# A change to a kernel

A Trainium2 kernel in raw Bass for eight cores. Each change is traced through the code before it is run; then its result is given, and at the end why.

## The inputs

From the reference program:

~~~python
D_MODEL = 1024
BATCH = 1
SEQ = 2048
DEPTH = 1
GRID_W = 64
CTX_LEN = 256
N_HEADS = 8
HEAD_DIM = 64
D_ATTN = N_HEADS * HEAD_DIM
D_HYENA = 512
HYENA_ORDER = 2
FILTER_HIDDEN = 64
POS_BANDS = 16
POS_FEATS = 1 + 2 * POS_BANDS
DECAY_TARGET = 1e-2
DECAY_FAST_PCT = 0.3
DECAY_SLOW_PCT = 1.5
D_FF = 2816
CONV_WIDTH = 3
WIN_ROWS = 8
WIN_COLS = 16
ROPE_BASE = 10000.0
RMS_EPS = 1e-6
N_BRANCHES = 2
N_MOD = 6
D_IN = 3 * D_ATTN + (HYENA_ORDER + 1) * D_HYENA + N_BRANCHES * D_MODEL
kernel_name = 'hybrid_na_hyena_convffn_dit_block'
~~~

The reference program's inputs, by name, type and shape, before any split over the cores:

~~~text
x: float32 [1, 2048, 1024]
c: float32 [1, 1024]
ctx: float32 [1, 256, 1024]
c_ctx: float32 [1024]
w_mod: float32 [1, 1024, 6144]
b_mod: float32 [1, 6144]
norm_mix_pre: float32 [1, 1024]
norm_mix_post: float32 [1, 1024]
norm_ffn_pre: float32 [1, 1024]
norm_ffn_post: float32 [1, 1024]
w_in: float32 [1, 1024, 5120]
b_in: float32 [1, 5120]
na_rpb: float32 [1, 8, 15, 31]
hy_conv_w: float32 [1, 3, 1536]
hy_conv_b: float32 [1, 1536]
hy_filt_w1: float32 [1, 33, 64]
hy_filt_b1: float32 [1, 64]
hy_filt_w2: float32 [1, 64, 64]
hy_filt_b2: float32 [1, 64]
hy_filt_w3: float32 [1, 64, 1024]
hy_filt_b3: float32 [1, 1024]
hy_sin_freq: float32 [1, 2, 64]
hy_decay: float32 [1, 2, 512]
hy_skip: float32 [1, 512]
w_o_na: float32 [1, 512, 1024]
w_o_hy: float32 [1, 512, 1024]
w_out: float32 [1, 1024, 1024]
ffn_w_up: float32 [1, 1024, 5632]
ffn_conv_w: float32 [1, 3, 5632]
ffn_conv_b: float32 [1, 5632]
ffn_w_down: float32 [1, 2816, 1024]
~~~

## The kernel

This version passes the check below. Parts that the changes do not touch are left out, as marked.

~~~python
from contextlib import ExitStack
import concourse.bass as bass
import numpy as np
from concourse import mybir
F32 = mybir.dt.float32
F32R = mybir.dt.float32r
ALU = mybir.AluOpType
ACT = mybir.ActivationFunctionType
AX = mybir.AxisListType
ds = bass.ds
P = 128
BANK = 512
CORES = 8
D_MODEL, SEQ, CTX = 1024, 2048, 256
KD = D_MODEL // P
N_HEADS, HEAD_DIM, GRID_W = 8, 64, 64
ROWS = SEQ // GRID_W
D_ATTN, D_HYENA, D_FF = 512, 512, 2816
KH = D_HYENA // P
# ... lines 20 to 26 left out
REACH = OWN + 4
SLOTS, OWN_SLOT = 13, 5
WIN = SLOTS * GRID_W
HALF_WIN = WIN // 2
# ... lines 31 to 34 left out
CXT = CTX // P
WT = (WIN - GRID_W) // P
KEY_TILES = CXT + WT + 1
Q0, K0, V0, U0, X00, GATE0, IN_CHUNKS = 0, 4, 8, 12, 20, 24, 40
# ... lines 39 to 42 left out
BLOCKS = SEQ // BLK
HALVES = BLOCKS + 1
# ... lines 45 to 63 left out
def scope(nc, ctx, tag):
    sems = []
    def sb(name, shape, dt=F32):
        return ctx.enter_context(nc.sbuf_tensor(f"{tag}_{name}", shape, dt))
    def ps(name, shape):
        return ctx.enter_context(nc.psum_tensor(f"{tag}_{name}", shape, F32))
    def sem(name):
        s = ctx.enter_context(nc.semaphore(f"{tag}_{name}"))
        sems.append(s)
        return s
    sb.tag = tag
# ... lines 75 to 88 left out
def setup_phase(nc, core):
    d = core.d
    with ExitStack() as ctx:
        sb, ps, sem, sems = scope(nc, ctx, "setup")
# ... lines 93 to 101 left out
def filter_phase(nc, core):
    d, vec, col = core.d, core.vec, core.norm_col
    half, quarter = SEQ, SEQ // 2
# ... lines 105 to 112 left out
    GROUPS, PER = MOD1 * P // BANK, BANK // P
    WM, XL, KABS, LAG, SQ = 4, 3, 4, 3, 4
    with ExitStack() as ctx:
        sb, ps, sem, sems = scope(nc, ctx, "filt")
        z, w1, w2 = sb("z", [2 * FEATS, half]), sb("w1", [2 * FEATS, P]), sb("w2", [P, P])
        w3 = sb("w3", [P, 2 * D_HYENA])
        sines = sb("sines", [P, 2, half])
        hid = sb("hid", [P, 4])
        decay = sb("decay", [P, 2, D_HYENA])
# ... lines 122 to 124 left out
        h1, h2, turns = (core.u[:, 1 + n, 0:half] for n in range(3))
# ... lines 126 to 128 left out
        dec = sb("dec", [P, 4, D_HYENA])
        kc = sb("kc", [P, 2, 2, D_HYENA])
        kabs = sb("kabs", [P, KABS, D_HYENA])
        ksel = sb("ksel", [P, 2, D_HYENA])
        knext = sb("knext", [1, D_HYENA])
        ksum = sb("ksum", [P, D_HYENA])
        sq, xsum = sb("sq", [P, SQ, BANK]), sb("xsum", [P, BANK])
        xl = sb("xl", [P, XL, WIN + CTX])
        rs, diag = sb("rs", [P, PER]), core.diag_first
        ps_h = ps("ps_h", [P, half])
# ... lines 139 to 141 left out
        x_in = [sem(f"x_in{h}") for h in range(2)]
# ... lines 143 to 162 left out
        block_ctx = ExitStack()
        block = block_ctx.enter_context(nc.Block())
        @block.sync
        def _(sp):
# ... lines 167 to 177 left out
            def load_local(k):
                if k >= XL:
                    sp.wait_ge(xl_used, k - XL + 1)
                sp.dma_start(xl[:, k % XL, 0:WIN], d["xw"][k]).then_inc(xl_in[k % XL], 16)
                sp.dma_start(xl[:, k % XL, WIN:], d["ctx"][k]).then_inc(xl_in[k % XL], 16)
            def load_tokens(g):
                for h in range(2):
                    half_k = slice(KD // 2 * h, KD // 2 * h + KD // 2)
                    sp.dma_start(core.x_group[:, g, half_k, :], d["x"][half_k, :, ds(BANK * g, BANK)].rearrange("k p t -> p k t")).then_inc(x_in[h], 16)
# ... lines 187 to 201 left out
            for h in range(2):
                sp.wait_ge(x_in[h], 16)
# ... lines 204 to 207 left out
            for c in range(FIRST):
                sp.dma_start(core.first_weights(c), d["w_in"][U0 + c]).then_inc(next_x, 16)
            for h in range(2):
                sp.wait_ge(x_in[h], 32)
# ... lines 212 to 229 left out
        def _(pe):
# ... lines 231 to 248 left out
            def tile(n):
# ... lines 250 to 258 left out
                nc.tensor.matmul(ps_h[:, ds(BANK * (n % 4), BANK)], sines[:, s, ds(P * t, P)], w3[:, ds(D_HYENA * s, D_HYENA)],
# ... lines 260 to 268 left out
            def local_squares(k):
                pe.wait_ge(xl_sq, k + 1)
                for row, lo, n in ((0, 0, HALF_WIN), (32, HALF_WIN, HALF_WIN), (64, WIN, CTX)):
# ... lines 272 to 299 left out
        def _(act):
            def square(k):
                if k % (KD // 2) == 0:
                    act.wait_ge(x_in[k // (KD // 2)], 16)
# ... lines 304 to 341 left out
            def magnitudes(n):
# ... lines 343 to 345 left out
                nc.scalar.activation(kabs[:, n % KABS, :], kc[:, n // 2 % 2, n % 2, :], ACT.Abs).then_inc(kabs_done, 1)
            def store(t):
                if t < 2:
                    for s in range(2):
                        act.wait_ge(kc_done, 2 * t + s + 1)
                        act.dma_start(d["kc"][BLOCKS * (1 - s), t], kc[:, t % 2, s, :]).then_inc(kc_stored[t % 2], 16)
                    return
                act.wait_ge(sel_done, t - 1)
                act.dma_start(d["kc"][t // 2, t % 2], ksel[:, t % 2, :]).then_inc(kc_stored[t % 2], 16)
# ... lines 355 to 379 left out
        def _(dve):
# ... lines 381 to 415 left out
            for t in range(N_T):
                r, b = t // 2, t % 2
                for s in range(2):
# ... lines 419 to 438 left out
                    nc.vector.tensor_tensor(kc[:, b, s, :], ps_h[:, ds(BANK * (n % 4), BANK)], dec[:, n % 4, :], ALU.mult).then_inc(kc_done, 1)
# ... lines 440 to 443 left out
                nc.vector.tensor_scalar(ksel[:, b, :], kc[:, b, 0, :], sel0(r), None, ALU.mult).then_inc(part, 1)
                if t == 2:
                    nc.vector.tensor_scalar(knext[:, :], kc[0:1, b, 0, :], sel1(r)[0:1, :], None, ALU.mult).then_inc(part, 1)
                dve.wait_ge(part, t if t > 2 else 2)
                if t == 2:
                    nc.vector.scalar_tensor_tensor(knext[:, :], kc[0:1, b, 1, :], sel0(r)[0:1, :], knext[:, :], ALU.mult, ALU.add)
                nc.vector.scalar_tensor_tensor(ksel[:, b, :], kc[:, b, 1, :], sel1(r), ksel[:, b, :], ALU.mult, ALU.add).then_inc(sel_done, 1)
            dve.wait_ge(xl_used, KD)
            nc.vector.tensor_scalar(core.rs[0:64, 0:HALF_WIN], ps_n[0:64, 0:HALF_WIN], RMS_EPS, None, ALU.add)
            nc.vector.tensor_scalar(core.rs[64:96, 0:CTX], ps_n[64:96, 0:CTX], RMS_EPS, None, ALU.add).then_inc(eps_added, 1)
# ... lines 454 to 465 left out
def hyena_input_phase(nc, core):
    d, vec, u, x_group = core.d, core.vec, core.u, core.x_group
    CHUNKS = 2 * KH
    GROUPS, PER = SEQ // BANK, BANK // P
    SLOTS_X, BANKS, OUTER = 14, 6, 2
    SQ_AT, MEAN_AT, SPREAD_AT = (0, 1, 2, 3), 4, 5
    with ExitStack() as ctx:
        sb, ps, sem, sems = scope(nc, ctx, "hyin")
        act_hi, act_lo = sb("act_hi", [P, SLOTS_X, BANK], F32R), sb("act_lo", [P, SLOTS_X, BANK], F32R)
        ring = Ring(nc, sb, sem, CHUNKS, FIRST)
# ... lines 476 to 481 left out
        x_in = [[sem(f"x_in{g}_{k}") for k in range(KD)] for g in range(2, GROUPS)]
# ... lines 483 to 485 left out
        mm_done, centre, carried, conv_step, conv_done, u_done, padded, own_step, own_rs_done = (
            sem(n) for n in ("mm_done", "centre", "carried", "conv_step", "conv_done", "u_done", "padded", "own_step", "own_rs_done"))
        block_ctx = ExitStack()
# ... lines 489 to 505 left out
        def _(sp):
            for g in range(2, GROUPS):
                for k in range(KD):
                    sp.wait_ge(act_lo_done, KD * (g - 2) + k + 1)
                    sp.dma_start(x_group[:, g % 2, k, :], d["x"][k][:, ds(BANK * g, BANK)]).then_inc(x_in[g - 2][k], 16)
        @block.gpsimd
        def _(pool):
            pool.memset(all_ones[:, :], 1.0).then_inc(ones_set, 1)
            for c in range(FIRST):
                ring.split_lo(pool, c, core.first_weights(c))
# ... lines 516 to 567 left out
        def _(act):
# ... lines 569 to 573 left out
            def square(g, k):
                if g >= 2:
                    act.wait_ge(x_in[g - 2][k], 16)
# ... lines 577 to 586 left out
            ring.split_hi(act, 0, core.first_weights(0))
            for k in range(KD):
                high(0, k)
                if k + 1 < FIRST:
                    ring.split_hi(act, k + 1, core.first_weights(k + 1))
# ... lines 592 to 613 left out
        def _(dve):
# ... lines 615 to 628 left out
            made, last_of = [0], {}
            def own_tokens(q, g):
                own = core.u_own[:, q, :]
                for j in range(2 * g - 1 if g else 0, 2 * g + 1):
                    part, mine = u[:, q, ds(BLK * j, LOCAL)], core.corec[:, OWN_BLK + j:OWN_BLK + j + 1]
                    if j == 0:
                        nc.vector.tensor_scalar(own, part, mine, None, ALU.mult).then_inc(own_step, 1)
                    else:
                        dve.wait_ge(own_step, last_of[q])
                        nc.vector.scalar_tensor_tensor(own, part, mine, own, ALU.mult, ALU.add).then_inc(own_step, 1)
                    made[0] += 1
                    last_of[q] = made[0]
# ... lines 641 to 696 left out
                    dve.wait_ge(spread, g + 2)
                    for k in range(KD):
                        scale(g + 1, k)
                    for k in range(KD):
                        low(g + 1, k)
            nc.vector.reciprocal(core.rs[:, :], core.rs[:, :]).then_inc(own_rs_done, 1)
            dve.wait_ge(own_rs_done, 1)
        block_ctx.close()
        clear(nc, sems)
def hyena_phase(nc, core):
    d, vec, u = core.d, core.vec, core.u
    W2 = 2 * D_HYENA
    PAIRS = 2
    NQ = REACH
    WQ, QB = 2, 2
    columns = [("x0", n) for n in range(KH)] + [("gate", n) for n in range(2 * KD)]
    with ExitStack() as ctx:
        sb, ps, sem, sems = scope(nc, ctx, "hy")
# ... lines 715 to 724 stand in the diff
        prod = sb("prod", [P, 2, 4, W2])
        total = sb("total", [P, FT, D_HYENA])
        corr = sb("corr", [BLOCKS, D_HYENA])
        u_own = core.u_own
        x_own, w_own = sb("x_own", [P, KD, NQ]), sb("w_own", [P, WQ, KD, P])
        pick, col = sb("pick", [P, 2, P]), sb("col", [P, 3, KD])
        own = ps("own", [P, QB, BANK])
        flip = ps("flip", [P, 2, D_HYENA])
        sums = ps("sums", [P, PAIRS, 2, BANK])
        dft_in, const_in, ends_in = sem("dft_in"), sem("const_in"), sem("ends_in")
        kc_in = [sem(f"kc_in{b}") for b in range(3)]
        flipped, ut_done, spec_mm, even_out, spec_done, k_step, prods, pool_prods, summed = (
            sem(n) for n in ("flipped", "ut_done", "spec_mm", "even_out", "spec_done", "k_step", "prods", "pool_prods", "summed"))
        last_summed = sem("last_summed")
        firsts, firsts_out, corr_step, inv_mm, scaled, y_done = (
            sem(n) for n in ("firsts", "firsts_out", "corr_step", "inv_mm", "scaled", "y_done"))
        own_step = sem("own_step")
# ... lines 742 to 747 stand in the diff
        work = [("half", 0)] + [w for i in range(1, HALVES) for w in (("half", i), ("block", BLOCKS - i))]
        made = {w: n + 1 for n, w in enumerate(work)}
        def columns_after(n):
            return range(n - 1, len(columns)) if n == len(work) - 1 else range(0)
        def columns_between(n):
            return range(max(n - 2 - (n == 3), 0), n - 1) if n > 2 else range(0)
        def by_pool(i):
            return i // 2
        def by_vector(i):
            return 4 * i - by_pool(i)
        @block.sync
        def _(sp):
            def load_columns(j):
                kind, m = columns[j]
                if j >= WQ:
                    sp.wait_ge(own_mm, j - WQ + 1)
                sp.dma_start(w_own[:, j % WQ, :, :], d["w_in"][(X00 if kind == "x0" else GATE0) + m]).then_inc(w_own_in[j % WQ], 16)
            sp.dma_start(dft[:, :, :, :], d["dft"]).then_inc(dft_in, 16)
            for i in range(2):
                sp.dma_start(kc[:, i, :, :], d["kc"][i].rearrange("s p c -> p s c")).then_inc(kc_in[i], 16)
            sp.dma_start(x_own[:, :, :], d["xw"][:, :, ds(REACH_AT, NQ)].rearrange("k p t -> p k t")).then_inc(own_in, 16)
            sp.dma_start(kc[:, 2, :, :], d["kc"][2].rearrange("s p c -> p s c")).then_inc(kc_in[2], 16)
            for j in range(WQ):
                load_columns(j)
            sp.dma_start(idft[:, :, :], d["idft"]).then_inc(const_in, 16)
            sp.dma_start(last_one[:, :], d["last_one"]).then_inc(const_in, 16)
            for j in range(BLOCKS):
                sp.dma_start(ends[j:j + 1, 0, :], d["kc"][BLOCKS - 1 - j, 0, 0:1, :]).then_inc(ends_in, 16)
                sp.dma_start(ends[j:j + 1, 1, :], d["kc"][BLOCKS + 1 - j, 0, 0:1, :] if j else d["kc_next"]).then_inc(ends_in, 16)
            for n, (kind, i) in enumerate(work):
                if kind == "half" and i + 3 < HALVES:
                    sp.wait_ge(spec_mm, 2 * (n + 1))
                    sp.dma_start(kc[:, i % 3, :, :], d["kc"][i + 3].rearrange("s p c -> p s c")).then_inc(kc_in[i % 3], 16)
# ... lines 781 to 786 stand in the diff
                for r in range(2):
                    m = 2 * n + r
                    if r:
                        for j in columns_between(n):
                            if j == QB - 1:
                                pe.wait_ge(own_scaled, KD)
                            project(j)
                    if m >= PAIRS:
                        before, odd = divmod(m - PAIRS, 2)
                        if odd:
                            pe.wait_ge(spec_done, 2 * before + 2)
                        else:
                            pe.wait_ge(even_out, before + 1)
                    for part in range(2):
                        last = nc.tensor.matmul(sums[:, m % PAIRS, part, :], dft[:, r, part, :], src[:, r, :], start=True, stop=True)
                    last.then_inc(spec_mm, 1)
            def project(j):
                pe.wait_ge(w_own_in[j % WQ], 16 * (j // WQ) + 16)
# ... lines 805 to 814 left out
            pe.wait_ge(pick_in, 16)
            near = HALF_WIN - REACH_AT
            nc.tensor.matmul(own[:, QB - 1, 0:near], pick[:, 0, :], core.rs[:, ds(REACH_AT, near)], start=True, stop=True)
            nc.tensor.matmul(own[:, QB - 1, near:NQ], pick[:, 1, :], core.rs[:, 0:NQ - near], start=True, stop=True).then_inc(spread, 1)
            pe.wait_ge(dft_in, 16)
            for n, (kind, i) in enumerate(work):
                if kind == "half":
                    if i:
                        for s in range(2):
# ... lines 824 to 830 left out
                            last.then_inc(flipped, 1)
                    pe.wait_ge(kc_in[i % 3], 16 * (i // 3) + 16)
                    spectrum(n, kc[:, i % 3, :, :])
# ... lines 834 to 843 left out
            for half, at in enumerate(halves):
                if half == 0:
# ... lines 846 to 848 left out
                for q in range(KH):
                    for f in at:
                        last = nc.tensor.matmul(out(q), total[:, f, ds(P * q, P)], idft[:, f, :], start=(f == 0), stop=(f == FT - 1))
                    if half:
# ... lines 853 to 858 left out
        def _(act):
            def own_columns(j):
                kind, m = columns[j]
                act.wait_ge(own_mm, j + 1)
                if kind == "x0":
# ... lines 864 to 868 left out
            act.dma_start(pick[:, :, :], d["pick"][:, 0:2, :]).then_inc(pick_in, 16)
            act.wait_ge(firsts, 1)
            nc.scalar.activation(corr[:, :], flip[0:BLOCKS, 0, :], ACT.Copy).then_inc(firsts_out, 1)
            for n, (kind, i) in enumerate(work):
                if kind == "half" and i:
                    for s in range(2):
                        act.wait_ge(flipped, 2 * (i - 1) + s + 1)
                        if i > 2:
                            act.wait_ge(spec_mm, 2 * made["block", BLOCKS - i + 2])
                        nc.scalar.activation(ut[:, i % 2, s, :], flip[:, s, :], ACT.Copy).then_inc(ut_done, 1)
                act.wait_ge(spec_mm, 2 * n + 1)
# ... lines 880 to 890 left out
        def _(dve):
# ... lines 892 to 894 left out
            def spectrum(n, dst):
                odd = sums[:, (2 * n + 1) % PAIRS, :, :]
                dve.wait_ge(even_out, n + 1)
                dve.wait_ge(spec_mm, 2 * n + 2)
# ... lines 899 to 904 left out
            for n, j in enumerate(range(BLOCKS - 3, BLOCKS)):
                for q in range(KH):
                    if n:
                        dve.wait_ge(own_step, KH * (n - 1) + q + 1)
                    nc.vector.scalar_tensor_tensor(u_own[:, q, :], u[:, q, ds(BLK * j, LOCAL)], core.corec[:, OWN_BLK + j:OWN_BLK + j + 1], u_own[:, q, :],
                                                   ALU.mult, ALU.add).then_inc(own_step, 1)
            spectrum(0, spec_d[:, 0, :, :])
            for i in range(1, HALVES):
# ... lines 913 to 915 left out
                spectrum(made["half", i] - 1, hi)
                dve.wait_ge(spec_done, 2 * made["half", i])
# ... lines 918 to 935 left out
                spectrum(made["block", BLOCKS - i] - 1, us)
                dve.wait_ge(k_step, 2 * i)
                dve.wait_ge(spec_done, 2 * made["block", BLOCKS - i])
# ... lines 939 to 949 left out
            dve.wait_ge(own_step, 3 * KH)
# ... lines 951 to 959 left out
        def _(pool):
# ... lines 961 to 963 left out
            for i in range(1, HALVES):
                us, ks, p = spec_u[:, i % 2, :, :], spec_k[:, i % 2, :, :], prod[:, i % 2, :, :]
                if i % 2 == 0:
                    pool.wait_ge(k_step, 2 * i)
                    pool.wait_ge(spec_done, 2 * made["block", BLOCKS - i])
# ... lines 969 to 990 left out
class Ring:
    def __init__(self, nc, sb, sem, slots, before=0):
        self.nc, self.slots, self.before = nc, slots, before
        shape = [P, slots, KD, P]
        self.hi = sb("w_hi", shape, F32R)
        with nc.sbuf_tensor(f"{sb.tag}_w_raw", shape, F32) as self.raw:
            pass
        self.lo = sb("w_lo", shape, F32R)
        self.come = [sem(f"w_in{b}") for b in range(slots)]
        self.hi_done, self.ready, self.used = sem("w_hi_done"), sem("w_ready"), sem("w_used")
    def load(self, sp, c, src, used=None):
        if c >= self.slots:
            sp.wait_ge(self.used, c - self.slots + 1 if used is None else used)
        sp.dma_start(self.raw[:, c % self.slots, :, :], src).then_inc(self.come[c % self.slots], 16)
    def split_hi(self, act, c, there=None):
        slot = c % self.slots
        if there is None:
            act.wait_ge(self.come[slot], 16 * ((c - self.before) // self.slots) + 16)
        self.nc.scalar.activation(self.hi[:, slot, :, :], self.raw[:, slot, :, :] if there is None else there, ACT.Copy).then_inc(self.hi_done, 1)
    def split_lo(self, pool, c, there=None):
        slot = c % self.slots
        pool.wait_ge(self.hi_done, c + 1)
        self.nc.gpsimd.tensor_tensor(self.lo[:, slot, :, :], self.raw[:, slot, :, :] if there is None else there,
                                     self.hi[:, slot, :, :].bitcast(F32), ALU.subtract).then_inc(self.ready, 1)
def local_phase(nc, core):
    d, vec, mod, corec = core.d, core.vec, core.mod, core.corec
    NQ = REACH
    BANKS = 6
    WM = 5
    MOD1, MOD2 = G_MIX, MOD_CHUNKS
    GROUPS = (MOD2 - MOD1) * P // BANK
# ... lines 1022 to 1033 stand in the diff
        q_rot = core.raw["q_rot"]
        q_bias = sb("q_bias", [P, KH])
        col = sb("col", [P, 2, 3, KD])
        acc = ps("acc", [P, BANKS, BANK])
        ms = ps("ms", [P, 2, BANK])
        cos, sin, partner = temp[:, 0, :], temp[:, 1, :], temp[:, 2:4, :]
        q_partner = partner.rearrange("p b t -> p (b t)")[:, 0:KH * NQ].rearrange("p (c t) -> p c t", t=NQ)
# ... lines 1041 to 1050 stand in the diff
        qp_in = sem("qp_in")
        cols, spread, rs_copied, scaled, act_hi_done, act_lo_done = (
            sem(n) for n in ("cols", "spread", "rs_copied", "scaled", "act_hi_done", "act_lo_done"))
        q_biased, evac, rot_step, rotated, x0_step, x0_done = (
            sem(n) for n in ("q_biased", "evac", "rot_step", "rotated", "x0_step", "x0_done"))
        order = [K0 + n for n in range(KH)] + [Q0 + n for n in range(KH)] + [V0 + n for n in range(KH)]
        jobs = ([("k", n) for n in range(KH)] + [("q", n) for n in range(KH)] + [("v", n) for n in range(2 * KEY_TILES)])
        banks, before, user, at_bank = [], [], {}, 0
        for kind, _n in jobs:
            mine = [(at_bank + m) % BANKS for m in range(3 if kind == "k" else 1)]
            at_bank += len(mine)
            banks.append(mine)
            before.append(max((user[b] for b in mine if b in user), default=None))
            user.update({b: len(banks) - 1 for b in mine})
        last_job = {}
        for j, (kind, n) in enumerate(jobs):
            c = {"k": n, "q": KH + n, "v": 2 * KH + 2 * (n // KEY_TILES) + 1}[kind]
            last_job[c] = j
            if kind == "v":
                last_job[c - 1] = j
        PIECES = KD * GROUPS
        FIRST_SUM = 2 * KH
        sums_at = {FIRST_SUM + (len(jobs) - FIRST_SUM) * (g + 1) // GROUPS - 1: g for g in range(GROUPS)}
        block_ctx = ExitStack()
        block = block_ctx.enter_context(nc.Block())
        def key_tile(t):
            if t < CXT:
                return ctx_hi, ctx_lo, ds(P * t, P), P
            if t < CXT + WT:
                return win_hi, win_lo, ds(GRID_W + P * (t - CXT), P), P
# ... lines 1081 to 1094 stand in the diff
            for c in range(2, ring.slots):
                load(c)
            for n in range(PIECES):
                g, kk = divmod(n, KD)
                if n >= WM:
                    sp.wait_ge(mod_step, n - WM + 1)
                sp.dma_start(wm[:, n % WM, :], d["w_mod"][:, kk // (KD // 2), kk % (KD // 2), ds(P * MOD1 + BANK * g, BANK)]).then_inc(wm_in[n % WM], 16)
# ... lines 1102 to 1112 stand in the diff
            nc.tensor.matmul(acc[:, banks[0][2], CTX:2 * CTX], pick[:, 2, :], core.rs[:, 0:CTX], start=True, stop=True).then_inc(spread, 1)
            def window_keys(j, c, kk):
                w = ring.hi[:, c % ring.slots, kk, :], ring.lo[:, c % ring.slots, kk, :]
                for h in range(2):
                    at = ds(HALF_WIN * h, HALF_WIN)
                    product(nc, acc[:, banks[j][h], 0:HALF_WIN], *w, win_hi[:, kk, at], win_lo[:, kk, at], kk == 0, kk == KD - 1)
            def context_keys(j, c, kk):
                w = ring.hi[:, c % ring.slots, kk, :], ring.lo[:, c % ring.slots, kk, :]
                return product(nc, acc[:, banks[j][2], 0:CTX], *w, ctx_hi[:, kk, :], ctx_lo[:, kk, :], kk == 0, kk == KD - 1)
            def keys(j, c):
                for kk in range(KD):
                    window_keys(j, c, kk)
                    last = context_keys(j, c, kk)
                return last
            def modulation(g):
                pe.wait_ge(mod_step, KD * (g + 1))
                for n in range(PER):
                    last = nc.tensor.matmul(ms[:, 0, PER * g + n:PER * g + n + 1], mod_sum[:, g % 2, ds(P * n, P)], ones[:, :], start=True, stop=True)
                last.then_inc(mod_mm, 1)
            def values(j, n):
                half, t = divmod(n, KEY_TILES)
                hi, lo, at, size = key_tile(t)
                slot = (2 * KH + 2 * half) % ring.slots
# ... lines 1136 to 1146 left out
            for j, (kind, n) in enumerate(jobs):
                c = {"k": n, "q": KH + n, "v": 2 * KH + 2 * (n // KEY_TILES) + 1}[kind]
# ... lines 1149 to 1155 left out
                    pe.wait_ge(rs_copied, 1)
                    pe.wait_ge(act_lo_done, 2 * KD)
                    for m in range(2):
                        for kk in range(KD):
                            last = context_keys(m, m, kk)
                        last.then_inc(mm_done, 1)
                    continue
                if j == 1:
                    continue
                pe.wait_ge(ring.ready, c + 1)
                if before[j] is not None:
                    pe.wait_ge(evac, before[j] + 1)
                last = keys(j, c) if kind == "k" else values(j, n) if kind == "v" else columns(j, c)
                last.then_inc(mm_done, 1)
                if j in sums_at:
                    if sums_at[j] == 0:
                        pe.wait_ge(ones_set, 1)
                        pe.wait_ge(scaled, 2 * KD)
# ... lines 1174 to 1187 stand in the diff
            ring.split_hi(act, 2)
            ring.split_hi(act, 3)
            split = 4
            def bias(c):
                return vec[:, VEC["b_in"] + c:VEC["b_in"] + c + 1]
            def partners(dst, src, come):
                for blk in range(4):
                    row = 32 * (blk ^ 1)
                    act.dma_start(dst[32 * blk:32 * blk + 32], src[row:row + 32]).then_inc(come, 16)
            for j, (kind, n) in enumerate(jobs):
                act.wait_ge(mm_done, j + 1)
                src = acc[:, banks[j][0], :]
                if kind == "k":
                    if j == 0:
                        act.wait_ge(act_lo_done, 2 * KD)
                    lo, hi = min(banks[j][:2]), max(banks[j][:2])
                    nc.scalar.activation(k[:, n, :].rearrange("p (h t) -> p h t", h=2), acc[:, lo:hi + 1, 0:HALF_WIN], ACT.Identity, bias=bias(K0 + n))
                    nc.scalar.activation(kx[:, n, :], acc[:, banks[j][2], 0:CTX], ACT.Identity, bias=bias(K0 + n)).then_inc(evac, 1)
                elif kind == "v":
                    half, t = divmod(n, KEY_TILES)
                    size = key_tile(t)[3]
                    nc.scalar.activation(v[0:size, t, ds(2 * P * half, 2 * P)], src[0:size, 0:2 * P], ACT.Copy).then_inc(evac, 1)
# ... lines 1210 to 1219 left out
                    act.wait_ge(rotated, KH)
                    partners(q_partner, q, qp_in)
                for c in range(ring.slots, len(order)):
                    if last_job[c - ring.slots] == j:
                        ring.load(act, c, d["w_in"][order[c]], j + 1)
                while split < len(order) and last_job[split - ring.slots] < j:
                    ring.split_hi(act, split)
                    split += 1
        @block.vector
        def _(dve):
            nc.vector.tensor_scalar(q_bias[:, :], vec[:, VEC["b_in"] + Q0:VEC["b_in"] + Q0 + KH], HEAD_DIM ** -0.5, None, ALU.mult).then_inc(q_biased, 1)
            for m in range(2):
                nc.vector.tensor_scalar(col[:, m, 2, :], mod[:, SC_MIX:SC_MIX + KD, m], 1.0, None, ALU.add).then_inc(cols, 1)
                nc.vector.tensor_copy(col[:, m, 1, :], mod[:, SH_MIX:SH_MIX + KD, m]).then_inc(cols, 1)
            dve.wait_ge(cols, 4)
            for m in range(2):
                nc.vector.tensor_tensor(col[:, m, 0, :], col[:, m, 2, :], vec[:, VEC["mix_pre"]:VEC["mix_pre"] + KD], ALU.mult).then_inc(cols, 1)
# ... lines 1237 to 1243 stand in the diff
                    dve.wait_ge(rs_copied, 1)
                    dve.wait_ge(c_in, 16)
                    nc.vector.scalar_tensor_tensor(x_ctx[:, n - KD, :], x_ctx[:, n - KD, :], col[:, 1, 0, n - KD:n - KD + 1], rs_ctx[:, :],
                                                   ALU.mult, ALU.mult).then_inc(scaled, 1)
            dve.wait_ge(cols, 6)
            dve.wait_ge(spread, 1)
            scale(0)
            for n in range(2 * KD):
                if n + 1 < 2 * KD:
                    scale(n + 1)
                dve.wait_ge(act_hi_done, n + 1)
                if n < KD:
                    nc.vector.scalar_tensor_tensor(win_lo[:, n, :], x_win[:, n, :], col[:, 0, 1, n:n + 1], win_hi[:, n, :].bitcast(F32),
                                                   ALU.add, ALU.subtract).then_inc(act_lo_done, 1)
                else:
                    nc.vector.scalar_tensor_tensor(ctx_lo[:, n - KD, :], x_ctx[:, n - KD, :], col[:, 1, 1, n - KD:n - KD + 1],
                                                   ctx_hi[:, n - KD, :].bitcast(F32), ALU.add, ALU.subtract).then_inc(act_lo_done, 1)
            dve.wait_ge(rot_in, 32)
# ... lines 1262 to 1312 left out
def attention_phase(nc, core):
    d, vec = core.d, core.vec
    UNITS = N_HEADS * TILES
    EXT = CTX + NB
    E_BUFS = 4
    HQ = 2 * N_HEADS
    EXT_H = CTX + WIN
    with ExitStack() as ctx:
        sb, ps, sem, sems = scope(nc, ctx, "att")
        k_raw, k_lo = (t[:, 0:KH * WIN].rearrange("p (c t) -> p c t", t=WIN) for t in (core.raw["kv"], core.low["kv"]))
        v_raw, v_lo = (t[:, KH * WIN:].rearrange("p (t c) -> p t c", c=D_ATTN) for t in (core.raw["kv"], core.low["kv"]))
        kx_lo, q_lo, qr_lo = core.low["kx"], core.low["q"], core.low["q_rot"]
        k_hi, kx_hi = sb("k_hi", [P, KH, WIN], F32R), sb("kx_hi", [P, KH, CTX], F32R)
# ... lines 1326 to 1333 left out
        bias_h, mask_h, e_h = sb("bias_h", [HQ, EXT_H]), sb("mask_h", [HQ, WIN]), sb("e_h", [HQ, EXT_H])
        pth_hi, pth_lo = sb("pth_hi", [P, KEY_TILES, HQ], F32R), sb("pth_lo", [P, KEY_TILES, HQ], F32R)
        own_head, pick_side, o_h = sb("own_head", [HQ, D_ATTN]), sb("pick_side", [HQ, 2]), sb("o_h", [HQ, D_ATTN])
        core.early = sb("early", [P, EARLY, KD, P])
# ... lines 1338 to 1349 left out
        block_ctx = ExitStack()
        block = block_ctx.enter_context(nc.Block())
        whole = slice(None)
        parts = [(core.raw["kx"], kx_hi, kx_lo, whole), (core.raw["q"], q_hi, q_lo, whole), (core.raw["q_rot"], qr_hi, qr_lo, whole)] + [
# ... lines 1354 to 1362 left out
        halo_chunks = [(P * t, P, t) for t in range(CXT)] + [(CTX, GRID_W, KEY_TILES - 1)] + [
            (CTX + GRID_W + P * t, P, CXT + t) for t in range(WT)]
        @block.sync
        def _(sp):
            for dst, src in ((bias_h[:, CTX:], "rpb_halo"), (mask_h[:, :], "mask_halo"), (mask[:, :, :], "mask"),
                             (own_head[:, :], "own_head"), (pick_side[:, :], "pick_side")):
                sp.dma_start(dst, d[src]).then_inc(const_in, 16)
            for u in range(UNITS):
                if u >= 2:
                    sp.wait_ge(logits, u - 1)
                sp.dma_start(bias[:, u % 2, CTX:], d["rpb"][u // TILES, u % TILES]).then_inc(bias_in[u % 2], 16)
# ... lines 1374 to 1377 left out
        def _(pool):
            pool.memset(bias[:, :, 0:CTX], 0.0)
            pool.memset(bias_h[:, 0:CTX], 0.0)
# ... lines 1381 to 1389 left out
            nc.gpsimd.tensor_tensor(bias_h[:, CTX:], bias_h[:, CTX:], mask_h[:, :], ALU.add).then_inc(halo_bias, 1)
            for u in range(UNITS):
                pool.wait_ge(bias_in[u % 2], 16 * (u // 2) + 16)
                nc.gpsimd.tensor_tensor(bias[:, u % 2, CTX:], bias[:, u % 2, CTX:], mask[:, u % TILES, :], ALU.add).then_inc(masked, 1)
        @block.tensor
        def _(pe):
            def score(u):
# ... lines 1397 to 1404 left out
                triple(out[:, 0:CTX], q_hi[at, c, mine], q_lo[at, c, mine], kx_hi[at, c, :], kx_lo[at, c, :])
                for lo, n in ((0, BANK - CTX), (BANK - CTX, NB - BANK + CTX)):
                    keys = ds(first + lo, n)
                    last = triple(out[:, CTX + lo:CTX + lo + n], qr_hi[at, c, mine], qr_lo[at, c, mine], k_hi[at, c, keys], k_lo[at, c, keys])
# ... lines 1409 to 1433 left out
            def halo_scores():
                pe.wait_ge(halo_q, 1)
                for c in range(KH):
                    ends, mine = (c == 0, c == KH - 1), ds(HQ * c, HQ)
                    pe.wait_ge(split_l, K_SPLIT + c + 1)
                    triple(s_ps[0:HQ, 0, 0:CTX], qh_hi[:, 0, mine], qh_lo[:, 0, mine], kx_hi[:, c, :], kx_lo[:, c, :], *ends)
# ... lines 1440 to 1492 left out
        def _(act):
            for raw, hi, _lo, c in parts:
                nc.scalar.activation(hi[:, c, :], raw[:, c, :], ACT.Copy).then_inc(split_h, 1)
# ... lines 1496 to 1538 left out
        def _(dve):
            def split_low(n):
                raw, hi, lo, c = parts[n]
                dve.wait_ge(split_h, n + 1)
                nc.vector.tensor_tensor(lo[:, c, :], raw[:, c, :], hi[:, c, :].bitcast(F32), ALU.subtract).then_inc(split_l, 1)
# ... lines 1544 to 1585 left out
            nc.vector.tensor_tensor_reduce(out=e_h[:, 0:CTX], in0=hs[:, 0, 0:CTX], in1=bias_h[:, 0:CTX], scale=1.0, scalar=MASKED, op0=ALU.add,
                                           op1=ALU.max, accum_out=st[:, 4:5])
            for g in range(2):
                at = ds(CTX + HALF_WIN * g, HALF_WIN)
# ... lines 1590 to 1620 left out
def merge_phase(nc, core):
# ... lines 1622 to 1624 left out
    with ExitStack() as ctx:
        sb, ps, sem, sems = scope(nc, ctx, "merge")
        ring = core.ring
# ... lines 1628 to 1637 left out
        x_in = sem("x_in")
# ... lines 1639 to 1646 left out
        block_ctx = ExitStack()
        block = block_ctx.enter_context(nc.Block())
        parts = (core.y_na, core.y_hy)
        def residual(engine, ops, chunks, scaled, x1_done):
            engine.wait_ge(x_in, 16)
# ... lines 1652 to 1660 left out
        def _(sp):
# ... lines 1662 to 1667 left out
            for c in range(2):
                ring.load(sp, c, d["w_merge"][KD + c])
            sp.dma_start(x1[:, :, :], d["xw"][:, :, ds(REACH_AT + 1, LOCAL)].rearrange("k p t -> p k t")).then_inc(x_in, 16)
            for c in range(2, S):
                ring.load(sp, c, d["w_merge"][KD + c])
            for c in range(EARLY + RAW, KD):
                load_first(c)
            for c in range(S, KD):
                ring.load(sp, c, d["w_merge"][KD + c])
            for c in range(S):
                ring.load(sp, KD + c, d["w_up"][c])
        @block.gpsimd
        def _(pool):
            pool.memset(eps[:, :], RMS_EPS).then_inc(eps_set, 1)
            pool.wait_ge(cols, 4)
            for c in range(KD + S - 2):
                ring.split_lo(pool, c)
# ... lines 1685 to 1718 left out
        def _(act):
            nc.scalar.activation(table_ahead[:, :], core.mean[:, 0:1], ACT.Sqrt)
            for n in range(KD):
                act.wait_ge(mixed_done, n + 1)
                nc.scalar.activation(mix_hi[:, n, :], mixed[:, n % 2, :], ACT.Copy).then_inc(mix_hi_done, 1)
                if n < S:
                    ring.split_hi(act, n)
# ... lines 1726 to 1729 left out
            for n in range(KD):
# ... lines 1731 to 1735 left out
                if 0 < n < KD - 1:
                    ring.split_hi(act, n + S - 1)
# ... lines 1738 to 1776 left out
def feed_forward_phase(nc, core):
# ... lines 1778 to 1781 left out
    with ExitStack() as ctx:
        sb, ps, sem, sems = scope(nc, ctx, "up")
        ring = core.ring
# ... lines 1785 to 1801 left out
        block_ctx = ExitStack()
# ... lines 1803 to 1814 left out
        def _(sp):
            for c in range(S, N):
                ring.load(sp, base + c, d["w_up"][c])
            for k in range(S):
                ring.load(sp, base + N + k, d["w_down"][k].rearrange("p (n c) -> p n c", c=P))
            for k in range(S, FF_CHUNKS):
                ring.load(sp, below + k, d["w_down"][k].rearrange("p (n c) -> p n c", c=P))
# ... lines 1822 to 1829 left out
        def _(pool):
            for c in range(base + S - 2, base + N + S - 2):
                ring.split_lo(pool, c)
            pool.memset(eps[:, :], RMS_EPS).then_inc(eps_set, 1)
            for k in range(S - 2, FF_CHUNKS):
                ring.split_lo(pool, below + k)
# ... lines 1836 to 1873 left out
        def _(act):
# ... lines 1875 to 1883 left out
            for c in range(S - 2, S):
                ring.split_hi(act, base + c)
            for c in range(N):
                act.wait_ge(mm_done, base + c + 1)
                if 0 < c < N - 1:
                    ring.split_hi(act, base + c + S - 1)
# ... lines 1890 to 1899 left out
            for k in range(S - 2, FF_CHUNKS):
                ring.split_hi(act, below + k)
# ... lines 1902 to 1953 left out
KEPT = (("kx", [P, KH, CTX]), ("q", [P, KH, REACH]), ("q_rot", [P, KH, REACH]))
def layer_program(nc, d):
    core = Core(nc, d)
    core.raw, core.low = {}, {}
    d["kc"] = nc.dram_tensor("scratch_kc", (HALVES, 2, P, D_HYENA), F32).ap()
    d["kc_next"] = nc.dram_tensor("scratch_kc_next", (1, D_HYENA), F32).ap()
    with ExitStack() as ctx:
        def sb(stack, name, shape, dt=F32):
            return stack.enter_context(nc.sbuf_tensor(name, shape, dt))
        core.out_stored = ctx.enter_context(nc.semaphore("out_stored"))
        core.vec, core.corec = sb(ctx, "vec", [P, N_VEC]), sb(ctx, "corec", [P, N_COREC])
        core.mod, core.rnorm = sb(ctx, "mod", [P, MOD_CHUNKS, 2]), sb(ctx, "rnorm", [P, KH])
        core.mean, core.ident = sb(ctx, "mean", [P, P]), sb(ctx, "ident", [P, P])
        core.cond, core.rs = sb(ctx, "cond", [P, KD, 2]), sb(ctx, "rs", [P, BANK])
        setup_phase(nc, core)
        with ExitStack() as s:
            def views(*tensors):
                with ExitStack() as t:
                    return [sb(t, *tensor) for tensor in tensors]
            core.raw["kv"], = views(("kv", [P, KH * WIN + KEY_TILES * D_ATTN]))
            core.low["kv"], = views(("kv_lo", [P, KH * WIN + KEY_TILES * D_ATTN], F32R))
            core.x1, core.ffn_hi, core.ffn_lo, core.rs_mix, core.col = views(
                ("x1", [P, KD, LOCAL]), ("ffn_hi", [P, KD, LOCAL], F32R), ("ffn_lo", [P, KD, LOCAL], F32R), ("rs_mix", [P, 2, LOCAL]), ("col", [P, 4, KD]))
            core.u = sb(s, "u", [P, KH, SEQ + 2])
            core.u_own = core.y_hy = sb(s, "u_own", [P, KH, LOCAL])
            with ExitStack() as t:
                core.diag_first, core.x_group = sb(t, "diag_first", [P, BANK]), sb(t, "x_group", [P, 2, KD, BANK])
                core.norm_col, core.const = sb(t, "norm_col", [P, 3, KD]), sb(t, "const", [P, 4, 2 * KH])
                filter_phase(nc, core)
                hyena_input_phase(nc, core)
# ... lines 1984 to 1989 stand in the diff
                core.raw["kx"] = sb(t, *KEPT[0])
                core.x_ctx, = views(("x_ctx", [P, KD, CTX]))
                for name, shape in KEPT[1:]:
                    core.raw[name] = sb(t, name, shape)
                local_phase(nc, core)
                attention_phase(nc, core)
            core.branch = sb(s, "branch", [P, KD, LOCAL])
            sb_ring, _ps, sem_ring, _sems = scope(nc, s, "ring")
            core.ring = Ring(nc, sb_ring, sem_ring, 5)
            merge_phase(nc, core)
            core.hid_hi, core.hid_lo = sb(s, "hid_hi", [P, FF_CHUNKS, OWN], F32R), sb(s, "hid_lo", [P, FF_CHUNKS, OWN], F32R)
            feed_forward_phase(nc, core)
def window_rows(c):
    first = c * OWN // GRID_W - OWN_SLOT
    rows = list(range(first, first + SLOTS))
    if c == 0:
        return [8, 9, 7, 6, 5, 0, 1, 2, 3, 4, 7, 8, 9]
    if c == CORES - 1:
# ... lines 2008 to 2012 left out
def neighbours(tokens, slots):
    qr, qc = np.asarray(tokens) // GRID_W, np.asarray(tokens) % GRID_W
    kr, kc = np.repeat(slots, GRID_W), np.tile(np.arange(GRID_W), len(slots))
    fresh = np.array([s not in list(slots[:n]) for n, s in enumerate(slots)])
    start = np.clip(qc - WIN_COLS // 2, 0, GRID_W - WIN_COLS)[:, None]
    in_cols = (kc[None] >= start) & (kc[None] < start + WIN_COLS)
    in_rows = np.array([[r in row_window(a) for r in kr] for a in qr]) & np.repeat(fresh, GRID_W)[None]
    dr = np.clip(kr[None] - qr[:, None] + WIN_ROWS - 1, 0, 2 * WIN_ROWS - 2)
    dc = np.clip(kc[None] - qc[:, None], 1 - WIN_COLS, WIN_COLS - 1) + WIN_COLS - 1
# ... lines 2022 to 2024 left out
def shared_constants():
    f = np.float32
    a = {"ident": np.eye(P, dtype=f), "mean": np.full((P, P), 1.0 / D_MODEL, f)}
    pick = np.zeros((P, SEQ // BANK, P), f)
    for g in range(SEQ // BANK):
        pick[32 * g, g] = 1.0
    a["pick"] = pick
# ... lines 2032 to 2043 left out
def core_constants(c):
# ... lines 2045 to 2068 left out
    cos, sin = np.zeros((P, WIN), f), np.zeros((P, WIN), f)
# ... lines 2070 to 2077 left out
    halo = np.zeros((2, WIN), f)
# ... lines 2079 to 2083 left out
def core_layout(c, x_t, na_rpb):
# ... lines 2085 to 2087 left out
    a = {"xw": np.ascontiguousarray(x_t[:, tok]).reshape(KD, P, WIN)}
# ... lines 2089 to 2097 left out
    a["rpb_halo"] = np.ascontiguousarray(np.stack(halo, 1)).reshape(2 * N_HEADS, WIN)
    return a
def laid_out(x, c, ctx, c_ctx, w_mod, b_mod, norm_mix_pre, norm_mix_post, norm_ffn_pre, norm_ffn_post,
             w_in, b_in, na_rpb, hy_conv_w, hy_conv_b, hy_filt_w1, hy_filt_b1, hy_filt_w2, hy_filt_b2,
             hy_filt_w3, hy_filt_b3, hy_sin_freq, hy_decay, hy_skip, w_o_na, w_o_hy, w_out,
             ffn_w_up, ffn_conv_w, ffn_conv_b, ffn_w_down):
    def tiles(w):
        k, n = w.shape[0] // P, w.shape[1] // P
# ... lines 2106 to 2108 left out
    def pairs(v):
        s = v.shape[:-1]
        return np.swapaxes(v.reshape(*s, 2, FF_CHUNKS, P), -3, -2).reshape(*s, 2 * D_FF)
    def head_order(v):
        n = 2 * D_ATTN
        qk = v[..., :n].reshape(*v.shape[:-1], n // HEAD_DIM, HEAD_DIM)[..., HEAD_ORDER]
        return np.concatenate([qk.reshape(*v.shape[:-1], n), v[..., n:]], -1)
    def hyena_order(v):
        x0, x1, vv = np.split(v, 3, -1)
        s = v.shape[:-1]
        both = np.stack([x1.reshape(*s, KH, P), vv.reshape(*s, KH, P)], -2)
        return np.concatenate([both.reshape(*s, 2 * D_HYENA), x0], -1)
# ... lines 2121 to 2125 left out
    a["ctx"] = np.ascontiguousarray(ctx[0].T).reshape(KD, P, CTX)
    a["cond"] = np.ascontiguousarray(np.stack([cols(c[0]), cols(c_ctx)], -1))
    a["w_mod"] = np.ascontiguousarray(w_mod[0].reshape(2, KD // 2, P, MOD_CHUNKS * P).transpose(2, 0, 1, 3))
    a["w_in"] = tiles(in_order(w_in[0]))
# ... lines 2130 to 2138 left out
    a["filt_b3"] = hy_filt_b3[0].reshape(2, D_HYENA)
    a["decay"] = hy_decay[0]
    return a, [core_layout(n, x_t, na_rpb[0]) for n in range(CORES)]
def build_program(nc, shapes):
    d = {n: nc.dram_tensor(f"in_{n}", shape, mybir.dt.from_np(dtype), kind="ExternalInput").ap() for n, (shape, dtype) in shapes.items()}
    d["out"] = nc.dram_tensor("out", (KD, P, OWN), F32, kind="ExternalOutput").ap()
    layer_program(nc, d)
def kernel(**inputs):
# ... lines 2147 to 2153 left out
    build_program(nc, {n: (a.shape, a.dtype) for n, a in cores[0].items()})
    result = run_bass_kernel_spmd(nc, [{f"in_{n}": a for n, a in arrays_c.items()} for arrays_c in cores], core_ids=list(range(CORES)))
    return np.ascontiguousarray(np.concatenate([result.results[c]["out"].reshape(D_MODEL, OWN) for c in range(CORES)], 1).T)[None]
~~~

## The check

Each version is built for the chip and then run in the instruction-level simulator with its race detector on. The run must end, and the outputs must be finite and agree with the reference within bounds. A version can fail by a data race, a semaphore race, a deadlock, NaN or inf, wrong values, a read of memory that it has not written, or a refusal by the build. The simulator fills memory that was never written with NaN and refuses most reads of bytes that still belong to an earlier tile.

## Change 1, to the kernel above

~~~diff
--- before.py
+++ after.py
@@ -715,10 +715,10 @@
         dft = sb("dft", [P, 2, 2, P])
         idft = sb("idft", [P, FT, LOCAL])
         last_one = sb("last_one", [BLOCKS, LOCAL])
-        kc = sb("kc", [P, 3, 2, D_HYENA])
         ends = sb("ends", [BLOCKS, 2, D_HYENA])
         ut = sb("ut", [P, 2, 2, D_HYENA])
         even = sb("even", [P, 2, 2, D_HYENA])
+        kc = sb("kc", [P, 3, 2, D_HYENA])
         spec_d = sb("spec_d", [P, 2, FT, D_HYENA])
         spec_u = sb("spec_u", [P, 2, FT, D_HYENA])
         spec_k = sb("spec_k", [P, 2, FT, D_HYENA])
@@ -742,6 +742,7 @@
         pick_in, own_in, cols, spread, own_scaled, own_done, own_mm, own_out = (
             sem(n) for n in ("pick_in", "own_in", "cols", "spread", "own_scaled", "own_done", "own_mm", "own_out"))
         w_own_in = [sem(f"w_own_in{b}") for b in range(WQ)]
+        next_in = sem("next_in")
         block_ctx = ExitStack()
         block = block_ctx.enter_context(nc.Block())
         flat = lambda t: t.rearrange("p f c -> p (f c)")
@@ -781,6 +782,16 @@
                 for j in (*columns_between(n), *columns_after(n)):
                     if j + WQ < len(columns):
                         load_columns(j + WQ)
+                if (kind, i) == ("half", HALVES - 1):
+                    sp.wait_ge(own_step, 3 * KH)
+                    sp.wait_ge(flipped, 2 * (HALVES - 1))
+                    sp.dma_start(core.pick, d["pick"][:, 0:3, :]).then_inc(next_in, 16)
+                    for k in range(KD):
+                        sp.dma_start(core.x_win[:, k, :], d["xw"][k]).then_inc(next_in, 16)
+                    sp.wait_ge(spec_mm, 2 * made["half", HALVES - 1])
+                    for c in range(2):
+                        sp.dma_start(core.kvq_first[:, c, :, :], d["w_in"][K0 + c]).then_inc(next_in, 16)
+            sp.wait_ge(next_in, 16 * (1 + KD + 2))
         @block.tensor
         def _(pe):
             def spectrum(n, src):
@@ -1022,12 +1033,12 @@
     PER = BANK // P
     with ExitStack() as ctx:
         sb, ps, sem, sems = scope(nc, ctx, "loc")
-        ring = Ring(nc, sb, sem, 4)
+        ring = Ring(nc, sb, sem, 4, before=2)
         mm_done = ring.used
         win_hi, win_lo = sb("win_hi", [P, KD, WIN], F32R), sb("win_lo", [P, KD, WIN], F32R)
         ctx_hi, ctx_lo = sb("ctx_hi", [P, KD, CTX], F32R), sb("ctx_lo", [P, KD, CTX], F32R)
         temp = sb("temp", [P, 4, WIN])
-        rs_ctx, pick = sb("rs_ctx", [P, CTX]), sb("pick", [P, 3, P])
+        rs_ctx, pick = sb("rs_ctx", [P, CTX]), core.pick
         wm_and_sum, ones = sb("wm_and_sum", [P, WM + 2, BANK]), sb("ones", [P, 1])
         wm, mod_sum = wm_and_sum[:, 0:WM, :], wm_and_sum[:, WM:, :]
         x0 = sb("x0", [P, KH, LOCAL])
@@ -1041,10 +1052,9 @@
         kv = core.raw["kv"]
         k, v = kv[:, 0:KH * WIN].rearrange("p (c t) -> p c t", t=WIN), kv[:, KH * WIN:].rearrange("p (t c) -> p t c", c=D_ATTN)
         kx, q = core.raw["kx"], core.raw["q"]
-        x_win = kv[:, 0:KD * WIN].rearrange("p (c t) -> p c t", t=WIN)
+        x_win = core.x_win
         x_ctx = core.x_ctx[:, :, :]
-        x_in = [sem(f"x_in{k}") for k in range(KD)]
-        c_in, rot_in, pick_in = sem("c_in"), sem("rot_in"), sem("pick_in")
+        c_in, rot_in = sem("c_in"), sem("rot_in")
         wm_in = [sem(f"wm_in{m}") for m in range(WM)]
         ones_set, mod_step, mod_mm, mod_done = (sem(n) for n in ("ones_set", "mod_step", "mod_mm", "mod_done"))
         part_in = [sem(f"part_in{b}") for b in range(2)]
@@ -1081,14 +1091,8 @@
             return win_hi, win_lo, ds(0, GRID_W), GRID_W
         @block.sync
         def _(sp):
-            sp.dma_start(pick[:, :, :], d["pick"][:, 0:3, :]).then_inc(pick_in, 16)
             def load(c):
                 ring.load(sp, c, d["w_in"][order[c]], last_job[c - ring.slots] + 1 if c >= ring.slots else 0)
-            load(0)
-            for n in range(KD):
-                sp.dma_start(x_win[:, n, :], d["xw"][n]).then_inc(x_in[n], 16)
-                if n == 0:
-                    load(1)
             sp.dma_start(x_ctx, d["ctx"].rearrange("k p t -> p k t")).then_inc(c_in, 16)
             sp.dma_start(cos, d["cos"]).then_inc(rot_in, 16)
             sp.dma_start(sin, d["sin"]).then_inc(rot_in, 16)
@@ -1102,11 +1106,12 @@
         @block.gpsimd
         def _(pool):
             pool.memset(ones[:, :], 1.0).then_inc(ones_set, 1)
-            for c in range(len(order)):
+            for c in range(2):
+                ring.split_lo(pool, c, core.kvq_first[:, c, :, :])
+            for c in range(2, len(order)):
                 ring.split_lo(pool, c)
         @block.tensor
         def _(pe):
-            pe.wait_ge(pick_in, 16)
             for h in range(2):
                 last = nc.tensor.matmul(ms[:, h, 0:HALF_WIN], pick[:, h, :], core.rs[:, 0:HALF_WIN], start=True, stop=True)
             last.then_inc(spread, 1)
@@ -1174,14 +1179,14 @@
                     modulation(sums_at[j])
         @block.scalar
         def _(act):
-            ring.split_hi(act, 0)
+            ring.split_hi(act, 0, core.kvq_first[:, 0, :, :])
             act.wait_ge(cols, 6)
             for m, (x, hi) in enumerate(((x_win, win_hi), (x_ctx, ctx_hi))):
                 for n in range(KD):
                     act.wait_ge(scaled, KD * m + n + 1)
                     nc.scalar.activation(hi[:, n, :], x[:, n, :], ACT.Identity, bias=col[:, m, 1, n:n + 1]).then_inc(act_hi_done, 1)
                     if m == 0 and n == 0:
-                        ring.split_hi(act, 1)
+                        ring.split_hi(act, 1, core.kvq_first[:, 1, :, :])
                         act.wait_ge(spread, 2)
                         nc.scalar.activation(rs_ctx[:, :], acc[:, banks[0][2], CTX:2 * CTX], ACT.Copy).then_inc(rs_copied, 1)
             act.wait_ge(q_biased, 1)
@@ -1237,7 +1242,6 @@
             win_halves = lambda n: x_win[:, n, :].rearrange("p (h t) -> p h t", h=2)
             def scale(n):
                 if n < KD:
-                    dve.wait_ge(x_in[n], 16)
                     nc.vector.scalar_tensor_tensor(win_halves(n), win_halves(n), col[:, 0, 0, n:n + 1], ms[:, :, 0:HALF_WIN], ALU.mult, ALU.mult
                                                    ).then_inc(scaled, 1)
                 else:
@@ -1984,6 +1988,14 @@
             core.gates = sb(s, "gates", [P, 2 * KD, LOCAL])
             core.x0_proj = sb(s, "x0_proj", [P, KH, REACH])
             core.y_na = core.x0_proj[:, :, 0:LOCAL]
+            kv = core.raw["kv"]
+            core.x_win = kv[:, 0:KD * WIN].rearrange("p (c t) -> p c t", t=WIN)
+            core.pick = kv[:, KD * WIN:KD * WIN + 3 * P].rearrange("p (g c) -> p g c", c=P)
+            with ExitStack() as t:
+                for name, shape in KEPT:
+                    sb(t, f"ahead_{name}", shape)
+                sb(t, "ahead_w_hi", [P, 4, KD, P], F32R)
+                core.kvq_first = sb(t, "kvq_first", [P, 2, KD, P])
             hyena_phase(nc, core)
             core.low["kx"], core.low["q"], core.low["q_rot"] = views(*((f"{name}_lo", shape, F32R) for name, shape in KEPT))
             with ExitStack() as t:
~~~

### Trace

1. Hunks.
- Hunk 1: in `hyena_phase`, `kc` moves behind `even`; the total size is unchanged.
- Hunk 2: new semaphore `next_in`.
- Hunk 3: at work item ("half", 8), SP issues 11 DMAs into `core.pick`, `core.x_win` and `core.kvq_first`, with waits on `own_step`, `flipped` and `spec_mm`, and a final wait on `next_in`.
- Hunk 4: the local ring gets `before=2`, and `pick` becomes `core.pick`.
- Hunk 5: `x_win` becomes `core.x_win`; `x_in` and `pick_in` go.
- Hunk 6: the loads of `pick`, weights 0 and 1, and `xw` go from the local phase.
- Hunks 7 and 8: `split_lo` and `split_hi` of chunks 0 and 1 read `kvq_first`; PE loses its `pick_in` wait.
- Hunk 9: `scale` loses `x_in[n]`.
- Hunk 10: the views are made before `hyena_phase`.

2. Sizes. WIN = 13*64 = 832, REACH = 260, LOCAL = 258. CXT = 2, WT = 768/128 = 6, KEY_TILES = 9. `kv` holds 4*832 + 9*512 = 7936 floats. `x_win` takes floats 0 to 6656, `pick` 6656 to 7040: inside `kv`. `u`, allocated at the same base after the views are released, holds 4*2050 = 8200 floats, so both targets lie wholly in `u`. `u_own` starts behind float 8200 and is not touched. The targets are therefore free once `u` has had its last reader.

3. Who reads `u` in the hyena phase? DVE reads it in the three-block `u_own` loop, 3*4 = 12 increments of `own_step`. SP has `sp.wait_ge(own_step, 3 * KH)`, which needs all twelve. PE reads it for the transposes, two `flipped` increments for each i in 1..8, total 16; SP waits for `2 * (HALVES - 1)` = 16. Matmuls complete in program order, so 16 covers every earlier PE read. The `firsts` product is also behind it: ACT consumes `firsts` before it handles `flipped` 1, and both use `flip`. DVE and Pool lines left out might read `u`; the printed ones do not. The overwrite is ordered as far as the print shows.

4. Where does `kvq_first` lie? Base B is behind `gates` and `x0_proj` in both phases. Ahead stack: kx 4096 B, q 4160, q_rot 4160, w_hi 4*8*128*4 = 16384; so `kvq_first` is B+28800 to B+36992. Hyena, new order: `dft` 2048; `idft` with FT = 4 (inferred from four W2-wide products per spectrum) 4*258*4 = 4128, to 6176; `last_one` 1032, to 7208 (7232 if rounded); `ends` 4096, to about 11328; `ut` 8192, to 19520; `even` 8192, to 27712; `kc` 12288, to 40000. The target is inside `kc`, 1088 B above its start. With FT = 2, `kc` would be about 25648 to 37936, still a cover. So the move of `kc` is what keeps `ut` and `even` clear.

5. Is `kc` dead? `work` is half 0, then (half i, block 8-i). ("half", 8) has n = 15, so `made` = 16, and SP waits `spec_mm` >= 32. Each item adds two, the last on the r = 1 matmuls of half 8. Every printed `kc` reader is a PE `spectrum` of a half; 32 means all have completed. The DMA writers of `kc` slots were awaited by PE through `kc_in` before those matmuls (halves 6, 7, 8 in slots 0, 1, 2). That closes both the read and the write side.

6. Can the new SP waits stall the machine? Column loads: at n = 15, `columns_between` is range(12, 14), so SP issues loads 14 and 15 before the new block, waiting for `own_mm` 13 and 14, which PE reaches in its own item 15. PE's item 15 then needs only DVE, ACT, `w_own_in[1]` for column 13, whose load SP issued at an earlier item, and `kc_in[2]`, whose last load was issued at ("half", 5). It reaches `spec_mm` 32 without anything SP issues later. At n = 16 PE projects 14, already loaded; SP then loads 16 and, for `columns_after` range(15, 20), 17 to 19. DVE's 12 `own_step` increments precede `spectrum(0)`. No cycle.

7. Final count: one `pick`, eight `xw`, two weights = 11 DMAs, 176; `16 * (1 + KD + 2)` = 176. Only the full total is awaited, so sharing one semaphore is harmless. SP leaves the block only after everything has landed, and the cleared semaphore is in `sems` through `sem`.

8. Do local engines need the removed waits? PE's `pick`, DVE's `x_win` and ACT's `kvq_first` reads are all in a later Block. The body of `clear` is left out; the previous phases hand `first_weights` and `x_group` over the same boundary. Here the deciding wait is SP's 176 before its block end.

9. Ring counts with `before=2`, four slots. c = 2, 3: (0//4, 1//4) give 16, from `load(2)` and `load(3)`. c = 4, 5: 2//4, 3//4 give 16, and those are the first DMAs into slots 0 and 1. c = 6: 4//4 = 1, 32, second in slot 2. c = 8: 6//4 = 1, 32, second in slot 0. c = 11: 9//4 = 2, 48, third in slot 3. All match.

10. Is `kvq_first` where the ring expects it? The local stack holds kx, then q and q_rot (`x_ctx` is only a view over them), then `w_hi`, the first tensor of the scope, then raw and `lo` at one address. `kvq_first` is raw slots 0 and 1. `x_ctx` ends at 4096+8192 = 12288 B, below `w_hi` at 12416, so its load misses the weights. `split_lo` waits `hi_done` c+1, then subtracts in place; the operands have the raw slot's shape and dtypes. Reloading slot 0 with c = 4 waits for `mm_done`, behind `ready` and so behind both reads. Chunks `K0 + c` equal `order[0:2]`.

11. Does anything in the local phase overwrite `pick` before its use? `pick` is float 3328 of `v`: tile 6 columns 256 on and tile 7 columns 0 to 127. ACT writes `v` only after `mm_done` of a value job; the `pick` matmuls are PE's first and complete earlier. `k` evacuation covers floats 0 to 3328, and at j = 0 ACT waits `act_lo_done` 16, after the last `x_win` read. `ms` is read by `scale` only after `spread` 1, on the second matmul. The three slices loaded match `pick[:, 2, :]`.

12. Space and operands: local shrinks by 1536 B, hyena keeps its total, and the ahead stack is smaller than hyena's. The DMAs go DRAM to SBUF with equal shapes, [128, 3, 128], [128, 832] and [128, 8, 128].

13. Weighing: no fault was met. The riskiest access is the write of `kvq_first` over live `kc`, closed by `sp.wait_ge(spec_mm, 2 * made["half", HALVES - 1])`; next is `x_win` over `u`, closed by the `own_step` and `flipped` waits. The remaining doubt is an unseen reader of `u`. The forecast is a pass.

Verdict before the run: it passes the check (chance of passing: 88 in 100).

### Result

The version passed the check. It also gave the right result on a Trainium2 chip.

## Why change 1 passed

A near version read memory that it had not written, or went out of bounds:

~~~text
RuntimeError: Attempt to read data for sbuf tensor loc_w_raw (id: 93) accessed memory that's potentially conflicting with
  - kvq_first (line 1964, 
~~~

From that version to this one:

~~~diff
--- before.py
+++ after.py
@@ -1107,5 +1107,7 @@
         def _(pool):
             pool.memset(ones[:, :], 1.0).then_inc(ones_set, 1)
-            for c in range(len(order)):
+            for c in range(2):
+                ring.split_lo(pool, c, core.kvq_first[:, c, :, :])
+            for c in range(2, len(order)):
                 ring.split_lo(pool, c)
         @block.tensor
@@ -1178,5 +1180,5 @@
         @block.scalar
         def _(act):
-            ring.split_hi(act, 0, ring.raw[:, 0, :, :])
+            ring.split_hi(act, 0, core.kvq_first[:, 0, :, :])
             act.wait_ge(cols, 6)
             for m, (x, hi) in enumerate(((x_win, win_hi), (x_ctx, ctx_hi))):
@@ -1185,5 +1187,5 @@
                     nc.scalar.activation(hi[:, n, :], x[:, n, :], ACT.Identity, bias=col[:, m, 1, n:n + 1]).then_inc(act_hi_done, 1)
                     if m == 0 and n == 0:
-                        ring.split_hi(act, 1, ring.raw[:, 1, :, :])
+                        ring.split_hi(act, 1, core.kvq_first[:, 1, :, :])
                         act.wait_ge(spread, 2)
                         nc.scalar.activation(rs_ctx[:, :], acc[:, banks[0][2], CTX:2 * CTX], ACT.Copy).then_inc(rs_copied, 1)
~~~

The weights of chunks 0 and 1 are the fragile handoff. In the hyena phase SP writes them under the name `kvq_first`. The local ring's `raw` slots 0 and 1 lie on the same bytes by address. The simulator refuses most reads of bytes that still belong to another tile, so an equal address is not enough. The reader must use the tensor that the DMA wrote.

This version does. `ring.split_hi(act, 0, core.kvq_first[:, 0, :, :])`, its twin for chunk 1 and `ring.split_lo(pool, c, core.kvq_first[:, c, :, :])` pass the written view, and `Ring` reads `there` in place of `self.raw`.

The near version passed `ring.raw[:, 0, :, :]` to ACT and let Pool fall back on `self.raw`. The message names exactly this: a read of `loc_w_raw` conflicting with `kvq_first`. It does not name the instruction; ACT's first split is likely, since Pool waits for `hi_done`. The rule comes from the message and the stated check. Whether the near version would harm a chip was not run.

Time is kept by SP: `spec_mm` 32 frees `kc` under the weights, and `sp.wait_ge(next_in, 16 * (1 + KD + 2))`, 176 for 11 DMAs, ends its block only when all data has landed.

The trace in hindsight. The forecast was right. The overwrite was decided by steps 4, 5 and 7, the addresses by step 10. Step 10 matched bytes, shapes and dtypes but never asked whether the bytes were read under the name that wrote them, the risk the near version shows.

Step 6 is false: "`columns_between` is range(12, 14), so SP issues loads 14 and 15". At n = 15 it is range(13, 14): only load 15, waiting for `own_mm` 14; load 14 belongs to n = 14. The absence of a cycle stands.

Step 3 rested on left-out transpose lines, step 4 on an inferred FT, step 8 on the left-out body of `clear`. The simulator pass shows no unordered reader of `u`.

To carry over. When a prefetch in one phase fills bytes that a later phase's tensor will occupy, check that the first reader names the tensor that was written, besides checking that the addresses agree and the old contents are dead.
